# A change to a kernel

A Trainium2 kernel in raw Bass. Each change is traced through the code before it is run; then its result is given, and at the end why.

## The inputs

From the reference program:

~~~python
D_MODEL = 1024
BATCH = 1
SEQ = 1024
DEPTH = 1
D_MIX = D_MODEL
NSA_HEADS = 8
NSA_KV_HEADS = 2
NSA_HEAD_DIM = 64
NSA_WIDTH = NSA_HEADS * NSA_HEAD_DIM
NSA_KV_WIDTH = NSA_KV_HEADS * NSA_HEAD_DIM
CMP_LEN = 32
CMP_STRIDE = 16
CMP_HIDDEN = 2 * NSA_HEAD_DIM
SLC_BLOCK = 64
SLC_TOPN = 16
WINDOW = 512
Q_BLOCK = 128
HG_HEADS = 4
HG_KEY_DIM = 128
HG_VAL_DIM = 128
HG_WIDTH = HG_HEADS * HG_VAL_DIM
HG_CHUNK = 64
ROPE_THETA = 500000.0
ROT_DIM = NSA_HEAD_DIM // 4
D_FF = 4 * D_MODEL
EPS = 1e-6
NEG = -1e30
IN_SPLITS = (NSA_WIDTH, NSA_KV_WIDTH, NSA_KV_WIDTH, NSA_KV_WIDTH, NSA_KV_WIDTH,
             NSA_KV_WIDTH, NSA_KV_WIDTH, NSA_HEADS * 3,
             HG_HEADS * HG_KEY_DIM, HG_HEADS * HG_KEY_DIM, HG_WIDTH, HG_WIDTH)
D_IN = sum(IN_SPLITS)
kernel_name = 'hymba_nsa_hgrn2_block'
_drawn_inputs = setup_inputs
def setup_inputs(seed: int = 0) -> dict:
    key = jax.random.key(seed)
    ks = jax.random.split(key, 18)
    f32 = jnp.float32
    def w(k, shape, fan_in):
        return jax.random.normal(k, shape, f32) * fan_in ** -0.5
    def gain(k, shape):
        return 1.0 + 0.02 * jax.random.normal(k, shape, f32)
    L = DEPTH
    return {
        'x': jax.random.normal(ks[0], (BATCH, SEQ, D_MODEL), f32),
        'attn_norm': gain(ks[1], (L, D_MODEL)),
        'w_in': w(ks[2], (L, D_MODEL, D_IN), D_MODEL),
        'q_norm': gain(ks[3], (L, NSA_HEAD_DIM)),
        'k_norm': gain(ks[4], (L, NSA_HEAD_DIM)),
        'cmp_pe_k': 0.02 * jax.random.normal(ks[5], (L, CMP_LEN, NSA_HEAD_DIM), f32),
        'cmp_w1_k': w(ks[6], (L, CMP_LEN * NSA_HEAD_DIM, CMP_HIDDEN), CMP_LEN * NSA_HEAD_DIM),
        'cmp_w2_k': w(ks[7], (L, CMP_HIDDEN, NSA_HEAD_DIM), CMP_HIDDEN),
        'cmp_pe_v': 0.02 * jax.random.normal(ks[8], (L, CMP_LEN, NSA_HEAD_DIM), f32),
        'cmp_w1_v': w(ks[9], (L, CMP_LEN * NSA_HEAD_DIM, CMP_HIDDEN), CMP_LEN * NSA_HEAD_DIM),
        'cmp_w2_v': w(ks[10], (L, CMP_HIDDEN, NSA_HEAD_DIM), CMP_HIDDEN),
        'nsa_out_norm': gain(ks[11], (L, NSA_WIDTH)),
        'hgrn_lb': 0.5 * jax.random.normal(ks[12], (L + 1, HG_HEADS * HG_KEY_DIM), f32),
        'hgrn_out_norm': gain(ks[13], (L, HG_VAL_DIM)),
        'w_out': w(ks[14], (L, D_MIX, D_MODEL), D_MIX),
        'mlp_norm': gain(ks[15], (L, D_MODEL)),
        'w_mlp_in': w(ks[16], (L, D_MODEL, D_FF), D_MODEL),
        'w_mlp_out': w(ks[17], (L, D_FF, D_MODEL), D_FF),
    }
def setup_inputs(seed=0):
    import zlib
    import numpy as np
    out = dict(_drawn_inputs(seed))
    spreads = {}
    factors = {'attn_norm': 3.052,
     'q_norm': 7.249,
     'k_norm': 8.0,
     'cmp_pe_k': 47.903,
     'nsa_out_norm': 36.96,
     'hgrn_out_norm': 7.829,
     'mlp_norm': 11.148,
     'cmp_pe_v': 8.0}
    for name, (base, spread) in spreads.items():
        noise = np.random.default_rng([zlib.crc32(name.encode()), seed]).standard_normal(out[name].shape)
        drawn = base * np.exp(spread * noise) if base else spread * noise
        out[name] = __import__('jax').numpy.asarray(drawn.astype(out[name].dtype))
    for name, factor in factors.items():
        out[name] = (out[name] * factor).astype(out[name].dtype)
    return out
~~~

## The kernel

This version passes the check below. Parts that the changes do not touch are left out, as marked.

~~~python
import numpy as np
import concourse.bass as bass
from concourse import mybir
F32 = mybir.dt.float32
F32R = mybir.dt.float32r
BF16 = mybir.dt.bfloat16
I32 = mybir.dt.int32
ALU = mybir.AluOpType
ACT = mybir.ActivationFunctionType
AX = mybir.AxisListType.X
P = 128
S = 1024
D = 1024
NT = S // P
KC = D // P
NH, NG, DK = 8, 2, 64
HPG = NH // NG
CMP_LEN, CMP_STRIDE = 32, 16
NCMP = (S - CMP_LEN) // CMP_STRIDE + 1
NCP = NCMP + 1
WIN_T = 512 // P
HH = 4
FF = 4096
BW = 512
# ... lines 25 to 27 left out
NSAW = 1304
# ... lines 29 to 35 left out
def constants():
# ... lines 37 to 41 left out
    eye = np.eye(P, dtype=np.float32)
    masks = np.zeros((P, 3 * P), np.float32)
# ... lines 44 to 52 left out
    for n, b in enumerate(LEVELS):
        same = (i[:, None] // (2 * b)) == (i[None, :] // (2 * b))
        tree[:, n * P:(n + 1) * P] = same & (i[:, None] % (2 * b) < b) & (i[None, :] % (2 * b) >= b)
    tree[:, len(LEVELS) * P:] = np.eye(P)
    return {"c_rope": rope, "c_eye": eye, "c_masks": as_bf16(masks), "c_cmask": as_bf16(cmask),
            "c_valid": np.ascontiguousarray(valid), "c_tree": tree}
class Steps:
    def __init__(self, sem):
        self.sem, self.base, self.n = sem, 0, 0
    def mark(self, ins):
        self.n += 1
        return ins.then_inc(self.sem, 1)
# ... lines 65 to 68 left out
    def enter(self, trip, per):
        self.start, self.per = self.base + self.n, per
        self.base, self.n = trip * per + self.start, 0
    def leave(self, trips):
        assert self.n == self.per, (self.n, self.per)
        self.base, self.n = self.start + trips * self.per, 0
class Items:
    def __init__(self):
        self.items = []
        for hh in range(2):
            self.items.append(("cmp", hh, 0, []))
            for t in range(NT):
                self.items.append(("slc", hh, t, list(range(t + 1))))
                self.items.append(("win", hh, t, list(range(max(0, t - WIN_T), t + 1))))
        self.per_head = len(self.items) // 2
        self.groups, self.of = [], {}
        self.prep = {}
        self.order = []
        out = {}
        for j in range(-1, len(self.items)):
            if j == -1:
                self._prep(0)
            elif j == PREP_AT:
                self._prep(1)
            if j >= 0:
                kind, hh, t, tiles = self.items[j]
                n = 4 if kind == "cmp" else len(tiles)
                self.of[j] = []
                for g0 in range(0, n, 4):
                    self.of[j].append(len(self.groups))
                    self.groups.append(dict(item=j, first=g0, n=min(4, n - g0)))
        use_a = use_v = use_pt = 0
        for m, g in enumerate(self.groups):
            if g["item"] is None:
                g["act"], g["dve"] = True, True
            else:
                g["act"] = m % 2 == 0 or g["n"] <= 1
                g["dve"] = not g["act"]
                g["pt"] = use_pt % PT_SLOTS
                g["ptn"] = use_pt
                use_pt += 1
            use_a += g["act"]
# ... lines 111 to 126 stand in the diff
    at = {"small": 197376}
    base = (nc.sbuf_base + 31) // 32 * 32
    def sb(name, shape, dt, offset=None):
        if offset is None:
            n = 2 if dt == BF16 else 4
            for k in shape[1:]:
                n *= k
            n = (n + 31) // 32 * 32
            offset = at["small"]
            at["small"] += n
        return nc.alloc_sbuf_tensor_at(name, list(shape), dt, offset=base + offset)
    HT_H = sb("hT_high", [P, KC, S], F32R, 0)
    HT_L = sb("hT_low", [P, KC, S], F32R, 32768)
    RING = 4
# ... lines 141 to 143 left out
    NSA_AT, FM_AT, HV_AT = 90112, 131840, 164608
    nsa = sb("nsa", [P, NT, NSAW], F32, NSA_AT)
# ... lines 146 to 152 left out
    rtmp = sb("rope_products", [P, 4, 14 * 8], F32, HV_AT + 9216)
    hsum, hrs_a, hrs_t, hrstd = (sb(n, [P, NT, 20], F32, HV_AT + 11264 + 640 * i)
                                 for i, n in enumerate(("h_sums", "h_rsqrt_a", "h_rsqrt_t", "h_rstd")))
    w1 = sb("cmp_w1", [P, 2, CMP_LEN, P], F32, HV_AT)
    kcab = sb("cmp_tokens", [P, 2, S], F32)
# ... lines 158 to 168 stand in the diff
    hK0 = sb("hgrn_k0", [P, BW], F32, 16384)
    hQ = sb("hgrn_qd", [P, 2, BW], F32, 24576)
    hK = sb("hgrn_kd", [P, 2, BW], F32, 28672)
    hD = sb("hgrn_diff", [P, 2, BW], F32, 32768)
    hE = sb("hgrn_exp", [P, 2, BW], F32, 36864)
# ... lines 174 to 184 left out
    h1_H = sb("hidden_high", [P, 4, S], F32R, NSA_AT)
    h1_L = sb("hidden_low", [P, 4, S], F32R, NSA_AT + 16384)
# ... lines 187 to 191 left out
    eye = sb("eye", [P, P], F32)
# ... lines 193 to 203 left out
    coef = sb("coef", [P, 2, NT, 2], F32, 63776)
    cmx = sb("cmp_max", [P, 3, NT], F32, 63904)
# ... lines 206 to 211 left out
    ps = nc.alloc_psum_tensor("ps", [P, 8, BW], F32)
# ... lines 213 to 255 left out
    t_full = sem("t_full")
    t_act = sem("t_bank_emptied_by_act")
    t_dve = sem("t_bank_emptied_by_dve")
    qk_done = sem("qk_done")
    max_done = sem("max_done")
    exp_done = sem("exp_done")
    csum_done = sem("csum_done")
    pv_done = sem("pv_done")
    o_free = sem("o_free")
    att_step = sem("att_step")
# ... lines 266 to 317 left out
    def split_chunk(eng, n, n4, j, width=BW, first=False):
# ... lines 319 to 325 left out
        eng.tensor_tensor(w_low[:, s, 0:width], w_raw[:, s, 0:width],
                          w_high[:, s, 0:width].bitcast(F32), ALU.subtract).then_inc(w_split, 1)
    def three_passes(out_ap, a_hl, b_hl, first, last):
        ins = None
# ... lines 330 to 370 left out
    def high_rows(act, r, t):
        for j in range(2):
            n = 2 * t + j
            act.wait_ge(rowsT_done, 16 * r + n + 1)
            nc.scalar.activation(hT_slice(HT_H, j, t), bank4(n % 4), ACT.Copy).then_inc(rows_high, 1)
    def low_rows(dve, r, t):
        for j in range(2):
            n = 2 * t + j
            dve.wait_ge(rows_high, 16 * r + n + 1)
            nc.vector.tensor_tensor(hT_slice(HT_L, j, t), bank4(n % 4), hT_slice(HT_H, j, t).bitcast(F32),
                                    ALU.subtract).then_inc(rows_low, 1)
# ... lines 382 to 387 left out
    def root_act(act, bufs, width):
        sums, _, log, root = bufs
# ... lines 390 to 392 left out
        act.activation(root, log, ACT.Exp, scale=-0.5).then_inc(root_ready, 1)
    def root_dve(dve, bufs, width):
# ... lines 395 to 397 left out
        vnorm.mark(dve.tensor_scalar(a, sums, 1.0 / width, EPS, ALU.mult, ALU.add))
        vnorm.mark(dve.tensor_tensor(t, r, r, ALU.mult))
        vnorm.wait(dve)
        vnorm.mark(dve.tensor_tensor(t, t, a, ALU.mult))
        vnorm.wait(dve)
        vnorm.mark(dve.tensor_scalar(t, t, -0.5, 1.5, ALU.mult, ALU.add))
        vnorm.wait(dve)
        vnorm.mark(dve.tensor_tensor(r, r, t, ALU.mult))
        vnorm.wait(dve)
    hid2 = nsa[:, 0, KC0:KC0 + 2 * P]
    hid_e = nsa[:, 1, KC0:KC0 + P].rearrange("p (g n) -> p g n", g=NG)[:, :, 0:NCMP]
    hid_ps = ps[:, 5:7, 0:NCMP]
    pre_x = [fm[:, n // 4, 2 * (n % 4):2 * (n % 4) + 2, :, :].rearrange("p c h t -> p (c h t)") for n in range(8)]
    pre_e = [kcab[:, i, :] for i in range(2)]
    it = Items()
    def key_stack(tensor, m):
# ... lines 414 to 426 stand in the diff
            old = [u for u in it.groups if u.get("ptn") == n][0]
            eng.wait_ge(pv_done, ib + (old["item"] + 1))
    def tree_halves(ap, b):
        v = ap.rearrange("p (n c) -> p n c", c=2 * b)
        return v[:, :, 0:b], v[:, :, b:2 * b]
    def per_head(ap):
        return ap.rearrange("p (h t) -> p h t", h=HH)
    ngain = nsa[:, 0, KC0:KC0 + BW]
    hgain = nsa[:, 0, KW0:KW0 + P]
    eg = [nsa[:, 1 + i, KC0:KC0 + BW] for i in range(2)]
    junk_mix = [nsa[:, 5 + i, KC0:KC0 + BW] for i in range(2)]
    osq = [nsa[:, 3 + i, KC0:KC0 + BW] for i in range(2)]
# ... lines 439 to 442 left out
    with nc.Block() as block:
        @block.sync
        def _(sp):
            for t in range(NT):
                sp.dma_start(x_in[:, t, :], x[0, t * P:(t + 1) * P, :]).then_inc(x_loaded[t], 16)
            for j in range(KC):
                load_chunk(sp, 0, j, w_in0[j * P:(j + 1) * P, 2 * BW:NSAW], TAIL, first=j < RING)
            for pair, col0 in enumerate((0, HQ0, HI0)):
                if pair == 2:
                    sp.wait_ge(prep_done, 1)
                    for kv, w in enumerate((cmp_w1_k, cmp_w1_v)):
                        for a in range(2):
                            sp.dma_start(w1[a * DK:(a + 1) * DK, kv, :, :], w[0].rearrange("(j d) h -> d j h", d=DK))\
                                .then_inc(c2_loaded, 16)
                with sp.Fori(0, 2) as i:
                    n = (i + (1 + 2 * pair)) * KC
                    for j in range(KC):
                        load_chunk(sp, n, j, w_in0[j * P:(j + 1) * P, bass.ds(i * BW + col0, BW)])
# ... lines 461 to 470 stand in the diff
                        sp.wait_ge(st_ready, NT + 1)
                        for t in range(NT):
                            sp.dma_start(x1[:, t, :], x[0, t * P:(t + 1) * P, :]).then_inc(x2_loaded, 16)
                    load_chunk(sp, W_OUT_AT, blk * KC + k, w_out[0, k * P:(k + 1) * P, blk * BW:(blk + 1) * BW])
            sp.wait_ge(rows_ready, 2 * NT)
            sp.dma_start(gain2[:], mlp_norm[0].partition_broadcast(P)).then_inc(g2_loaded, 16)
            with sp.Fori(0, NF) as i:
                for j in range(KC):
                    load_chunk(sp, i * 16 + MLP_AT, j, w_mlp_in[0, j * P:(j + 1) * P, bass.ds(i * BW, BW)])
                for j in range(KC):
                    half, fc = divmod(j, 4)
                    load_chunk(sp, i * 16 + MLP_AT, KC + j,
                               w_mlp_out[0, bass.ds(i * BW + fc * P, P), half * BW:(half + 1) * BW])
            for t in range(NT):
                sp.wait_ge(res_out, 16 * (NF + 1) - NT + t + 1)
                sp.dma_start(out[0, t * P:(t + 1) * P, :], x1[:, t, :]).then_inc(out_sent, 16)
            sp.wait_ge(out_sent, 16 * NT)
        @block.gpsimd
        def _(pool):
# ... lines 490 to 492 left out
            for j in range(KC):
                split_chunk(pool, 0, 0, j, TAIL, first=j < RING)
            for pair in range(3):
                with pool.Fori(0, 2) as i:
                    for j in range(KC):
                        split_chunk(pool, (i + (1 + 2 * pair)) * KC, (i + (1 + 2 * pair)) * 2, j)
# ... lines 499 to 501 left out
            for n in range(4):
                if n >= 2:
                    pool.wait_ge(t_full, 2 * (n - 1))
                col = (KS0, KW0)[n // 2] + (n % 2) * DK
                stage_head(n, n % 2, nsa[:, :, col:col + DK])
# ... lines 507 to 513 stand in the diff
            pool.memset(hone[:], 1.0).then_inc(fill_set, 1)
            pool.memset(hA[:], 0.0).then_inc(fill_set, 1)
            pool.memset(hQ[:, :, :], 0.0).then_inc(fill_set, 1)
            pool.memset(hK[:, :, :], 0.0).then_inc(fill_set, 1)
            pool.wait_ge(fill_set, 1)
            pool.memset(hone[:].rearrange("p (n t) -> p n t", t=P)[:, :, 0:1], 0.0).then_inc(fill_set, 1)
            for n in range(4):
                f2 = fm[:, 1, 2 * n:2 * n + 2, :, :].rearrange("p c h t -> p (c h t)")
                pool.tensor_scalar(hk[:, 2 * n:2 * n + 2, :].rearrange("p c x -> p (c x)"), f2, -1.0, 1.0,
                                   ALU.mult, ALU.add).then_inc(k_done, 1)
            pool.wait_ge(bc_done, 4)
            with pool.Fori(0, NT) as c:
                bc = fm[:, 1, bass.ds(c, 1), :, :].rearrange("p a h t -> p (a h t)")
                k_c = hk[:, bass.ds(c, 1), :].rearrange("p a x -> p (a x)")
                def keys(n):
# ... lines 529 to 536 left out
                    pool.tensor_tensor(tree_halves(hK[:, n % 2, :], LEVELS[n])[0], tree_halves(k_c, LEVELS[n])[0],
                                       tree_halves(hE[:, n % 2, :], LEVELS[n])[0], ALU.mult).then_inc(kk_ready, 1)
# ... lines 539 to 554 left out
                pool.tensor_tensor(hKd[:], k_c, hEe[:, 1, :], ALU.mult).then_inc(kd_ready, 1)
# ... lines 556 to 561 left out
        def _(act):
# ... lines 563 to 584 left out
            def evacuate(b, blk, dst):
# ... lines 586 to 589 left out
                act.activation(dst, ps[:, b, 0:dst.shape[-1]] if len(dst.shape) == 2 else
                               ps[:, b, :].rearrange("p (c t) -> p c t", t=P), ACT.Copy).then_inc(proj_out, 1)
# ... lines 592 to 596 left out
            for t in range(NT):
# ... lines 598 to 601 left out
                act.activation(sq[:, t % 2, :], nsa[:, t, 0:NHEADCOL * DK], ACT.Square).then_inc(sq_ready, 1)
            act.activation(gates[:, :, :], nsa[:, :, GT0:NSAW], ACT.Exp, scale=-1.0).then_inc(gates_exp, 1)
            act.wait_ge(sq_summed, NT)
            root_act(act, head_bufs, DK)
            with act.Fori(0, 2) as i:
                for b in range(8):
                    c, half = divmod(b, 2)
                    evacuate(b, i + 3, fm[:, bass.ds(i, 1), 4 * half:4 * half + 4, c, :].rearrange("p a c t -> p (a c) t"))
            act.wait_ge(smallT, 1)
            act.activation(peT[:, :, :].rearrange("p a j -> p (a j)"), ps[:, 0, 0:2 * CMP_LEN], ACT.Copy).then_inc(smallT_out, 1)
            act.activation(lb[:, 0:2, :].rearrange("p a h -> p (a h)"), ps[:, 0, 64:64 + 2 * HH], ACT.Copy).then_inc(smallT_out, 1)
            act.wait_ge(hid_step, 3)
            act.activation(lb[:, 2:4, :], lb[:, 2:4, :], ACT.Exp).then_inc(lb_exp, 1)
            for kv in range(2):
                act.wait_ge(hid_full, kv + 1)
                act.activation(hid_e, hid_ps, ACT.Exp, scale=-1.0).then_inc(hid_exp, 1)
                act.wait_ge(cmp_full, kv + 1)
                if kv == 0:
                    act.activation(kc_H[:, :, :].rearrange("p g n -> p (g n)"), ps[:, 0, 0:P], ACT.Copy).then_inc(cmp_high, 1)
            act.wait_ge(pool_set, 2)
            for a in range(2):
                act.activation(vc[a * DK:(a + 1) * DK, a, :, :].rearrange("p g d -> p (g d)"),
                               ps[a * DK:(a + 1) * DK, 7, 0:P], ACT.Copy).then_inc(cmp_high, 1)
            for n in range(8):
                if n >= 2:
                    act.wait_ge(pre_done, n - 1)
                else:
                    act.wait_ge(proj_out, 40)
                act.activation(pre_e[n % 2], pre_x[n], ACT.Exp, scale=-1.0).then_inc(pre_exp, 1)
            with act.Fori(0, 2) as i:
                for t in range(NT):
# ... lines 633 to 664 stand in the diff
                    for m in it.of[j]:
                        if it.groups[m]["act"]:
# ... lines 667 to 675 stand in the diff
            act.wait_ge(o_free, 72)
            for n in range(4):
                f2 = fm[:, 1, 2 * n:2 * n + 2, :, :].rearrange("p c h t -> p (c h t)")
                if n >= 2:
                    act.wait_ge(bc_done, n - 1)
                act.activation(hlf[:, n % 2, :], f2, ACT.Ln).then_inc(ln_done, 1)
            with act.Fori(0, NT) as c:
                bc = fm[:, 1, bass.ds(c, 1), :, :].rearrange("p a h t -> p (a h t)")
                for n, b in enumerate(LEVELS):
# ... lines 685 to 689 left out
                    act.activation(e2, d2, ACT.Exp).then_inc(e_half, 1)
                    act.activation(e1, d1, ACT.Exp, scale=-1.0).then_inc(e_ready, 1)
                act.wait_ge(st_ready, c + 1)
                act.activation(hEe[:, 0, :], bc, ACT.Exp).then_inc(eb_ready, 1)
                act.wait_ge(de_ready, c + 1)
                act.activation(hEe[:, 1, :], hDe[:], ACT.Exp).then_inc(ee_ready, 1)
                act.wait_ge(KT_full, c + 1)
                act.activation(hKT[:], ps[:, 3, :], ACT.Copy).then_inc(KT_ready, 1)
                act.wait_ge(st_full, c + 1)
                act.activation(hv[:, 0, bass.ds(c, 1), :].rearrange("p a x -> p (a x)"), ps[:, 2, :], ACT.Copy)\
# ... lines 700 to 702 left out
            for t in range(NT):
                if t >= 2:
                    act.wait_ge(ysum_ready, t - 1)
                act.activation(junk_mix[t % 2], nsa[:, t, 0:BW], ACT.Square, accum_out=ssq[:, t:t + 1]).then_inc(ysum_ready, 1)
# ... lines 707 to 711 left out
                act.activation(eg[t % 2], hv[:, 1, t, :], ACT.Exp, scale=-1.0).then_inc(eg_ready, 1)
# ... lines 713 to 728 left out
            with act.Fori(0, NF) as i:
                def high(b):
                    act.wait_ge(sqd, i * 8 + (b + 1))
                    c, half = divmod(b, 2)
                    act.activation(h1_H[:, c, half * BW:(half + 1) * BW], relu2[:, b % 4, :], ACT.Copy).then_inc(h_high, 1)
# ... lines 734 to 743 left out
        def _(dve):
            dve.wait_ge(c_loaded, 16 * NCONST)
            def rows(t):
                if t >= 2:
                    dve.wait_ge(rowsT_done, 2 * (t - 1))
                dve.scalar_tensor_tensor(row[:, t % 2, :], x_in[:, t, :], rstd[:, t:t + 1], gain_row[:],
                                         ALU.mult, ALU.mult).then_inc(rows_ready, 1)
# ... lines 751 to 757 left out
            for t in range(NT):
                dve.wait_ge(sq_ready, t + 1)
                dve.tensor_reduce(hsum[:, t, 0:NHEADCOL],
                                  sq[:, t % 2, :].rearrange("p (h d) -> p h d", d=DK), AX, ALU.add).then_inc(sq_summed, 1)
# ... lines 762 to 816 left out
            for kv in range(2):
# ... lines 818 to 836 left out
                dve.tensor_tensor(hid2.rearrange("p (g a n) -> p g a n", g=NG, a=2)[:, :, :, 0:NCMP],
                                  hid_ps.unsqueeze(2).to_broadcast([P, NG, 2, NCMP]),
                                  hid_e.unsqueeze(2).to_broadcast([P, NG, 2, NCMP]), ALU.mult).then_inc(hid_ready, 1)
                if kv == 0:
                    dve.wait_ge(cmp_high, 1)
                    dve.tensor_tensor(kc_L[:, :, :].rearrange("p g n -> p (g n)"), ps[:, 0, 0:P],
                                      kc_H[:, :, :].rearrange("p g n -> p (g n)").bitcast(F32), ALU.subtract).then_inc(cmp_low, 1)
            pr = Steps(pre_step)
            for n in range(8):
                e = pre_e[n % 2]
                dve.wait_ge(pre_exp, n + 1)
                pr.mark(dve.tensor_scalar(e, e, 1.0, None, ALU.add))
                pr.wait(dve)
                pr.mark(dve.reciprocal(e, e))
                pr.wait(dve)
                if n < 4:
                    dve.tensor_tensor(pre_x[n], pre_x[n], e, ALU.mult).then_inc(pre_done, 1)
                else:
                    for c in range(2):
                        x3 = pre_x[n][:, c * BW:(c + 1) * BW].rearrange("p (h t) -> p h t", t=P)
                        e3 = e[:, c * BW:(c + 1) * BW].rearrange("p (h t) -> p h t", t=P)
                        pr.mark(dve.tensor_tensor(x3, e3, lb[:, 1, :].unsqueeze(2).to_broadcast([P, HH, P]), ALU.mult))
                        pr.wait(dve)
                        ins = dve.tensor_tensor(x3, x3, lb[:, 0, :].unsqueeze(2).to_broadcast([P, HH, P]), ALU.add)
# ... lines 861 to 867 stand in the diff
                i = g * 2 + pr
                tb, ab, vb, ib = i * len(it.groups) + 8, i * it.n_act + 8, i * it.n_dve + 8, i * len(it.items)
                def prep(hh):
# ... lines 871 to 877 stand in the diff
                    if kind != "cmp":
                        sv = scores_view(j)
# ... lines 880 to 886 stand in the diff
                                      cmx[:, 0, :].unsqueeze(2).to_broadcast([P, NT, NCP]), ALU.subtract).then_inc(max_done, 1)
                def finalize(j):
# ... lines 889 to 895 stand in the diff
                        y = nsa[:, :, bass.ds(ycol, DK)]
                        at_.mark(dve.reciprocal(cmx[:, 2, :], cmx[:, 1, :]))
                        at_.wait(dve)
                        at_.mark(dve.tensor_tensor(cmx[:, 2, :], cmx[:, 2, :],
# ... lines 900 to 906 stand in the diff
                    c = coef[:, hh, t, :]
                    dve.wait_ge(exp_done, ib + (j + 1))
                    at_.mark(dve.reciprocal(c, rsums[:, hh, t, :]))
                    at_.wait(dve)
# ... lines 911 to 943 stand in the diff
                    at_.enter(g * 2 + pr, 2 * (3 + 3 * NT))
                    att_dve(g, pr)
            at_.leave(4)
            dve.wait_ge(fill_set, 5)
            dve.wait_ge(t_full, 8 + 4 * len(it.groups))
            dve.memset(hst[:], 0.0).then_inc(st_ready, 1)
            for n in range(4):
# ... lines 951 to 953 left out
                dve.tensor_tensor_scan(f2, hone[:], hlf[:, n % 2, :], 0.0, ALU.mult, ALU.add).then_inc(bc_done, 1)
# ... lines 955 to 957 left out
            with dve.Fori(0, NT) as c:
                sst.enter(c, HH - 1)
                q_c = fm[:, 0, bass.ds(c, 1), :, :].rearrange("p a h t -> p (a h t)")
                def merge(u):
# ... lines 962 to 965 left out
                    dve.copy_predicated(per_head(hA[:]), tree[:, u, :].unsqueeze(1).to_broadcast([P, HH, P]),
                                        per_head(ps[:, u % 2, :])).then_inc(A_merged, 1)
                dve.wait_ge(st_ready, c + 1)
                for n, b in enumerate(LEVELS):
# ... lines 970 to 972 left out
                    dve.tensor_tensor(tree_halves(hQ[:, n % 2, :], b)[1], tree_halves(q_c, b)[1],
                                      tree_halves(hE[:, n % 2, :], b)[1], ALU.mult).then_inc(q_ready, 1)
# ... lines 975 to 977 left out
                dve.tensor_tensor(hQe[:], q_c, hEe[:, 0, :], ALU.mult).then_inc(qe_ready, 1)
# ... lines 979 to 989 left out
            for t in range(NT):
# ... lines 991 to 1000 left out
                dve.tensor_tensor(gt, gt, eg[t % 2], ALU.mult).then_inc(mg_ready, 1)
# ... lines 1002 to 1004 left out
            for t in range(NT):
# ... lines 1006 to 1013 left out
                dve.tensor_tensor(row2[:, t % 2, BW:D], o, hv[:, 1, t, :], ALU.mult).then_inc(rows_ready, 1)
# ... lines 1015 to 1017 left out
            def add_banks(full, count, used, half):
                for t in range(NT):
# ... lines 1020 to 1024 left out
                    dve.tensor_tensor(xs, ps[:, t, :], xs, ALU.add).then_inc(res_out, 1)
# ... lines 1026 to 1029 left out
            for g in range(2):
                root_dve(dve, cols_of(48 + 4 * g, 52 + 4 * g), D)
                for t in range(4 * g, 4 * g + 4):
# ... lines 1033 to 1036 left out
                    dve.scalar_tensor_tensor(row2[:, t % 2, :], x1[:, t, :], rstd[:, 48 + t:49 + t], gain2[:],
                                             ALU.mult, ALU.mult).then_inc(rows_ready, 1)
# ... lines 1039 to 1041 left out
            with dve.Fori(0, NF) as i:
# ... lines 1043 to 1048 left out
                for b in range(8):
                    dve.wait_ge(m1_out, i * 8 + (b + 1))
                    dve.tensor_tensor(relu2[:, b % 4, :], relu[:, b % 4, :], relu[:, b % 4, :], ALU.mult).then_inc(sqd, 1)
# ... lines 1052 to 1057 left out
        def _(pe):
# ... lines 1059 to 1061 left out
            def compress_pe(pe):
# ... lines 1063 to 1066 left out
                nc.tensor.transpose(ps[:, 0, 64:64 + 2 * HH], lb_rows[:], eye[0:2 * HH, 0:2 * HH]).then_inc(smallT, 1)
# ... lines 1068 to 1116 left out
            for m in range(8):
# ... lines 1118 to 1120 left out
                if m >= 2:
                    pe.wait_ge(t_dve, m - 1)
                stack_half(pe, m, n % 2, half)
            pe.wait_ge(m_loaded, 32)
            def att_pe(g, pr):
                i = g * 2 + pr
                ab, vb, ib = i * it.n_act + 8, i * it.n_dve + 8, i * len(it.items)
                def bank_free(m):
                    if m < 2:
                        pe.wait_ge(t_act, ab)
                        pe.wait_ge(t_dve, vb)
                        return
                    u = it.groups[m - 2]
                    if u["act"]:
                        pe.wait_ge(t_act, ab + u["act_after"])
                    if u["dve"]:
                        pe.wait_ge(t_dve, vb + u["dve_after"])
                def prep(hh):
                    pe.wait_ge(stage_ready, i * 2 + (4 + hh + 1))
                    for half, m in enumerate(it.prep[hh]):
                        bank_free(m)
# ... lines 1142 to 1148 stand in the diff
                        for t in range(NT):
                            o = ps[:, s_, t * NCP:(t + 1) * NCP]
                            for k_ in (kc_H, kc_L):
                                ins = nc.tensor.matmul(o, QT[:, hh, t * P:(t + 1) * P],
                                                       k_[:, bass.ds(g, 1), :].rearrange("p a n -> p (a n)"),
                                                       start=False, stop=t == NT - 1 and k_ is kc_L, skip_group_check=True)
                        ins.then_inc(qk_done, 1)
                        return
                    br = int(kind == "win")
                    w = max(2, len(tiles)) * P
                    nb = 1 if w <= BW else 2
                    mask_at = {(nb - 1, len(tiles) * P // nb - P): 1}
                    if br and t >= WIN_T:
# ... lines 1162 to 1168 stand in the diff
                                                   k_[:, br, bass.ds(g, 1), tiles[0] * P + b * (w // nb):tiles[0] * P + (b + 1) * (w // nb)]
# ... lines 1170 to 1176 stand in the diff
                    pe.wait_ge(exp_done, ib + (j + 1))
                    for m in it.of[j]:
# ... lines 1179 to 1192 stand in the diff
                            pe.wait_ge(t_act, ab + u["act_after"])
                        else:
                            pe.wait_ge(t_dve, vb + u["dve_after"])
                        for q in range(u["n"]):
                            lhs = pT[:, u["pt"], q * P:(q + 1) * P]
# ... lines 1198 to 1220 stand in the diff
            with pe.Fori(0, NG) as g:
                with pe.Fori(0, 2) as pr:
                    att_pe(g, pr)
            pe.wait_ge(bc_done, 4)
            with pe.Fori(0, NT) as c:
                def product(u, lhs, rhs):
                    for h in range(HH):
                        ins = nc.tensor.matmul(ps[:, u % 2, h * P:(h + 1) * P], lhs(h), rhs(h), start=True, stop=True)
# ... lines 1229 to 1237 left out
                product(7, lambda h: hK0[:, h * P:(h + 1) * P],
                        lambda h: fm[:, 0, bass.ds(c, 1), h, :].rearrange("p a t -> p (a t)"))
                pe.wait_ge(kd_ready, c + 1)
                for h in range(HH):
                    ins = nc.tensor.transpose(ps[:, 3, h * P:(h + 1) * P], hKd[:, h * P:(h + 1) * P], eye[:])
# ... lines 1243 to 1266 left out
            with pe.Fori(0, NF) as i:
# ... lines 1268 to 1270 left out
                for j in range(KC):
                    half, fc = divmod(j, 4)
                    s_ = (KC + j) % RING
# ... lines 1274 to 1291 left out
def kernel(**inputs):
# ... lines 1293 to 1300 left out
    for name, a in data.items():
        arrays[f"in_{name}_dram"] = a
        args.append(nc.dram_tensor(f"in_{name}_dram", a.shape, _mybir.dt.from_np(a.dtype), kind="ExternalInput").ap())
# ... lines 1304 to 1307 left out
~~~

## The check

Each version is built for the chip and then run in the instruction-level simulator with its race detector on. The run must end, and the outputs must be finite and agree with the reference within bounds. A version can fail by a data race, a semaphore race, a deadlock, NaN or inf, wrong values, a read of memory that it has not written, or a refusal by the build. The simulator fills memory that was never written with NaN and refuses most reads of bytes that still belong to an earlier tile. The race detector takes semaphore waits and drains, with what follows from them, as order. Queue order serves between TensorE's matmuls and transposes, except in the row-tile case below; on another engine it does not order a compute instruction's write after an earlier compute instruction's read, whatever the distance. It also counts as data races, when nothing orders them, two engines on one PSUM bank and 32-partition quadrant, reads included; two matmuls from different row tiles of one tiling mode into one bank and quadrant; and two Pool instructions in which different Q7 cores both read or both write the same 16 partitions, the cores being counted from each operand's start partition. A wait on an engine's compute instruction covers its earlier compute instructions. Most reads of SBUF or PSUM bytes last written under another tensor's name are refused, padding included.

## Change 1, to the kernel above

~~~diff
--- before.py
+++ after.py
@@ -111,16 +111,37 @@
             use_v += g["dve"]
             g["act_after"], g["dve_after"] = use_a, use_v
         self.n_act, self.n_dve, self.n_pt = use_a, use_v, use_pt
+        self.place()
         assert use_pt % PT_SLOTS == 0 and len(self.groups) % 2 == 0
-    def alloc(self, j):
-        kind, hh, t, _ = self.items[j]
-        return 9 * hh + (0 if kind == "cmp" else 1 + t)
+    def place(self):
+        last = [-1] * S_BANKS
+        self.banks, self.before = [], []
+        for j, (kind, _, _, tiles) in enumerate(self.items):
+            choices = [[b] for b in range(S_BANKS)] if len(tiles) <= 4 else [[b, b + 1] for b in range(S_BANKS - 1)]
+            mine = min(choices, key=lambda c: (any(self.output_near(last[b], j) for b in c), max(last[b] for b in c)))
+            self.banks.append(mine)
+            self.before.append([last[b] for b in mine if last[b] >= 0])
+            for b in mine:
+                last[b] = j
+    def output_near(self, u, j):
+        near = u >= 0 and self.items[u][0] == "cmp" and j < u + AHEAD + 3
+        return near
+    def pair(self, j):
+        hh, k = divmod(j, self.per_head)
+        return NT * hh + (k - 1) // 2
+    def pair_end(self, n):
+        return (NT + 1) * (n // NT) + 2 + n % NT
     def _prep(self, hh):
         self.prep[hh] = [len(self.groups), len(self.groups) + 1]
         for half in range(2):
             self.groups.append(dict(item=None, hh=hh, half=half, n=4))
 PREP_AT = 9
-PT_SLOTS = 5
+PT_SLOTS = 10
+P_SLOTS = 4
+AHEAD = 3
+S_BANKS = 4
+T_BANK = 4
+O_BANK = 6
 def program(nc, x, attn_norm, w_in, q_norm, k_norm, cmp_pe_k, cmp_w1_k, cmp_w2_k, cmp_pe_v, cmp_w1_v,
             cmp_w2_v, nsa_out_norm, hgrn_lb, hgrn_out_norm, w_out, mlp_norm, w_mlp_in, w_mlp_out,
             c_rope, c_eye, c_masks, c_cmask, c_valid, c_tree, out):
@@ -158,11 +179,11 @@
     KS_H = sb("k_high", [P, 2, NG, S], F32R, 0)
     KS_L = sb("k_low", [P, 2, NG, S], F32R, 16384)
     QT = sb("q_stack", [P, 2, S], F32R, 32768)
-    probs = sb("probs", [P, 2, S], F32, 40960)
-    pT = sb("probs_T", [P, PT_SLOTS, BW], F32, 49152)
+    probs = sb("probs", [P, P_SLOTS, S], F32, 65536)
+    pT = sb("probs_T", [P, PT_SLOTS, BW], F32, 40960)
     masks = sb("masks", [P, 3 * P], BF16, 61440)
     cmask = sb("cmask", [P, NT * NCP], BF16, 62464)
-    cdiff = sb("cmp_diff", [P, BW], F32, 59392)
+    cdiff = sb("cmp_diff", [P, BW], F32, 81920)
     stage = sb("stage", [P, 2, NT, 2, DK], F32, 197376)
     hk = sb("hgrn_k", [P, NT, BW], F32, 0)
     hlf = sb("hgrn_logf", [P, 2, 2 * BW], F32, 16384)
@@ -414,13 +435,13 @@
         return tensor[:, m // 4, (m // 2) % 2, (m % 2) * BW:(m % 2 + 1) * BW]
     def stack_half(pe, m, slot, half):
         for q in range(4):
-            ins = nc.tensor.transpose(ps[:, 4 + m % 2, q * P:(q + 1) * P],
+            ins = nc.tensor.transpose(ps[:, T_BANK + m % 2, q * P:(q + 1) * P],
                                       stage[:, slot, 4 * half + q, :, :].rearrange("p a d -> p (a d)"), eye[:])
         ins.then_inc(t_full, 1)
     def scores_view(j):
         w = len(it.items[j][3]) * P
-        b = 2 * (j % 2)
-        return ps[:, b, 0:w] if w <= BW else ps[:, b:b + 2, 0:w // 2]
+        b = it.banks[j]
+        return ps[:, b[0], 0:w] if w <= BW else ps[:, b[0]:b[0] + 2, 0:w // 2]
     def pt_free(eng, m, ib):
         n = it.groups[m]["ptn"] - PT_SLOTS
         if n >= 0:
@@ -461,10 +482,10 @@
             sp.wait_ge(w_used, 8 * len(blocks))
             sp.dma_start(masks[:], c_masks.bitcast(BF16)).then_inc(m_loaded, 16)
             sp.dma_start(cmask[:], c_cmask.bitcast(BF16)).then_inc(m_loaded, 16)
+            sp.wait_ge(o_free, 72)
             for blk in range(2):
                 for k in range(KC):
                     if blk == 0 and k == RING:
-                        sp.wait_ge(o_free, 72)
                         sp.dma_start(tree[:, :, :].rearrange("p n t -> p (n t)"), c_tree).then_inc(t_loaded, 16)
                         sp.dma_start(ngain, nsa_out_norm[0].partition_broadcast(P)).then_inc(g_loaded, 16)
                         sp.dma_start(hgain, hgrn_out_norm[0].partition_broadcast(P)).then_inc(g_loaded, 16)
@@ -507,7 +528,9 @@
             with pool.Fori(0, NG) as g:
                 with pool.Fori(0, 2) as pr:
                     for hh in range(2):
-                        pool.wait_ge(t_full, (g * 2 + pr) * len(it.groups) + (6 + 2 * hh))
+                        done = it.prep[hh][1] + 1
+                        per = -(-(2 * len(it.groups) + done + 2 - 2 * hh) // 3)
+                        pool.wait_ge(t_full, (g * 2 + pr) * per + (6 + 2 * hh))
                         stand_alone(pool)
                         stage_head(None, hh, nsa[:, :, bass.ds(g * 256 + pr * 128 + hh * DK, DK)])
             pool.wait_ge(o_free, 72)
@@ -633,32 +656,33 @@
                     evacuate(t, i + 5, hv[:, bass.ds(i, 1), t, :].rearrange("p a c -> p (a c)"))
             for m in range(8):
                 act.wait_ge(t_full, m + 1)
-                act.activation(key_stack(KS_H, m), ps[:, 4 + m % 2, :], ACT.Copy).then_inc(t_act, 1)
+                act.activation(key_stack(KS_H, m), ps[:, T_BANK + m % 2, :], ACT.Copy).then_inc(t_act, 1)
             def att_act(g, pr):
                 i = g * 2 + pr
                 tb, ab, ib = i * len(it.groups) + 8, i * it.n_act + 8, i * len(it.items)
                 def prep(hh):
                     for half, m in enumerate(it.prep[hh]):
                         act.wait_ge(t_full, tb + (m + 1))
-                        act.activation(QT[:, hh, half * BW:(half + 1) * BW], ps[:, 4 + m % 2, :], ACT.Copy).then_inc(t_act, 1)
+                        act.activation(QT[:, hh, half * BW:(half + 1) * BW], ps[:, T_BANK + m % 2, :], ACT.Copy).then_inc(t_act, 1)
                 def exponentials(j):
                     kind, hh, t, tiles = it.items[j]
                     act.wait_ge(max_done, ib + (j + 1))
-                    act.wait_ge(t_full, tb + (it.of[j - 2][-1] + 1 if j >= 2 else 0))
+                    act.wait_ge(t_full, tb + (it.of[j - P_SLOTS][-1] + 1 if j >= P_SLOTS else 0))
                     if kind == "cmp":
-                        act.activation(probs[:, j % 2, 0:BW], cdiff[:], ACT.Exp).then_inc(exp_done, 1)
+                        act.activation(probs[:, j % P_SLOTS, 0:BW], cdiff[:], ACT.Exp).then_inc(exp_done, 1)
                         return
-                    if j in (2, it.per_head + 2):
+                    if j in (P_SLOTS, it.per_head + P_SLOTS):
                         act.wait_ge(csum_done, i * 2 + (hh + 1))
                     sv = scores_view(j)
                     w = len(tiles) * P
-                    o = probs[:, j % 2, 0:w]
+                    o = probs[:, j % P_SLOTS, 0:w]
                     if len(sv.shape) == 3:
                         o = o.rearrange("p (a b) -> p a b", a=2)
                     act.activation(o, sv, ACT.Exp, bias=negmax[:, j:j + 1],
                                    accum_out=rsums[:, hh, t, int(kind == "win"):int(kind == "win") + 1]).then_inc(exp_done, 1)
                 prep(0)
                 exponentials(0)
+                exponentials(1)
                 for j in range(len(it.items)):
                     if j == PREP_AT:
                         prep(1)
@@ -667,9 +691,9 @@
                             act.wait_ge(t_full, tb + (m + 1))
                             pt_free(act, m, ib)
                             n = it.groups[m]["n"] * P
-                            act.activation(pT[:, it.groups[m]["pt"], 0:n], ps[:, 4 + m % 2, 0:n], ACT.Copy).then_inc(t_act, 1)
-                    if j + 1 < len(it.items):
-                        exponentials(j + 1)
+                            act.activation(pT[:, it.groups[m]["pt"], 0:n], ps[:, T_BANK + m % 2, 0:n], ACT.Copy).then_inc(t_act, 1)
+                    if j + 2 < len(it.items):
+                        exponentials(j + 2)
             with act.Fori(0, NG) as g:
                 with act.Fori(0, 2) as pr:
                     att_act(g, pr)
@@ -861,7 +885,7 @@
                         ins.then_inc(pre_done, 1) if c else pr.mark(ins)
             for m in range(8):
                 dve.wait_ge(t_act, m + 1)
-                dve.tensor_tensor(key_stack(KS_L, m), ps[:, 4 + m % 2, :], key_stack(KS_H, m).bitcast(F32),
+                dve.tensor_tensor(key_stack(KS_L, m), ps[:, T_BANK + m % 2, :], key_stack(KS_H, m).bitcast(F32),
                                   ALU.subtract).then_inc(t_dve, 1)
             at_ = Steps(att_step)
             def att_dve(g, pr):
@@ -871,7 +895,7 @@
                     for half, m in enumerate(it.prep[hh]):
                         dve.wait_ge(t_act, ab + it.groups[m]["act_after"])
                         q = QT[DK:P, hh, half * BW:(half + 1) * BW]
-                        dve.tensor_tensor(q, ps[DK:P, 4 + m % 2, :], q.bitcast(F32), ALU.subtract).then_inc(t_dve, 1)
+                        dve.tensor_tensor(q, ps[DK:P, T_BANK + m % 2, :], q.bitcast(F32), ALU.subtract).then_inc(t_dve, 1)
                 def maximum(j):
                     kind, hh, t, tiles = it.items[j]
                     dve.wait_ge(qk_done, ib + (j + 1))
@@ -880,7 +904,7 @@
                         dve.tensor_reduce(negmax[:, j:j + 1], sv, AX if len(sv.shape) == 2 else mybir.AxisListType.XY,
                                           ALU.max, negate=True).then_inc(max_done, 1)
                         return
-                    sv = ps[:, 2 * (j % 2), :].rearrange("p (t n) -> p t n", n=NCP)
+                    sv = ps[:, it.banks[j][0], :].rearrange("p (t n) -> p t n", n=NCP)
                     at_.mark(dve.tensor_reduce(cmx[:, 0, :], sv, AX, ALU.max))
                     at_.wait(dve)
                     dve.tensor_tensor(cdiff[:].rearrange("p (t n) -> p t n", n=NCP), sv,
@@ -889,7 +913,6 @@
                     kind, hh, t, tiles = it.items[j]
                     head3 = g * 12 + pr * 6 + 3 * hh
                     ycol = g * 256 + pr * 128 + hh * DK
-                    bank = 6 + it.alloc(j) % 2
                     if kind == "slc":
                         return
                     if kind == "cmp":
@@ -900,7 +923,7 @@
                                                    gates[:, :, bass.ds(head3, 1)].rearrange("p t a -> p (t a)"), ALU.mult))
                         at_.wait(dve)
                         dve.wait_ge(pv_done, ib + (j + 1))
-                        dve.tensor_tensor(y, ps[:, bank, :].rearrange("p (t d) -> p t d", d=DK),
+                        dve.tensor_tensor(y, ps[:, it.banks[j][0], :].rearrange("p (t d) -> p t d", d=DK),
                                           cmx[:, 2, :].unsqueeze(2).to_broadcast([P, NT, DK]), ALU.mult).then_inc(o_free, 1)
                         return
                     y = nsa[:, t, bass.ds(ycol, DK)]
@@ -911,33 +934,35 @@
                     at_.mark(dve.tensor_tensor(c, c, gates[:, t, bass.ds(head3 + 1, 2)], ALU.mult))
                     at_.wait(dve)
                     dve.wait_ge(pv_done, ib + (j + 1))
-                    dve.wait_ge(o_free, i * 18 + (hh * 9 + 1 + t))
-                    at_.mark(dve.scalar_tensor_tensor(y, ps[:, bank, 0:DK], coef[:, hh, t, 0:1], y, ALU.mult, ALU.add))
+                    dve.wait_ge(o_free, i * 18 + (hh * 9 + 1))
+                    o_bank = O_BANK + it.pair(j) % 2
+                    at_.mark(dve.scalar_tensor_tensor(y, ps[:, o_bank, 0:DK], coef[:, hh, t, 0:1], y, ALU.mult, ALU.add))
                     at_.wait(dve)
-                    dve.scalar_tensor_tensor(y, ps[:, bank, DK:2 * DK], coef[:, hh, t, 1:2], y, ALU.mult, ALU.add)\
+                    dve.scalar_tensor_tensor(y, ps[:, o_bank, DK:2 * DK], coef[:, hh, t, 1:2], y, ALU.mult, ALU.add)\
                         .then_inc(o_free, 1)
                 prep(0)
                 maximum(0)
+                maximum(1)
                 for j in range(len(it.items)):
                     if j == PREP_AT:
                         prep(1)
-                    if j + 1 < len(it.items):
-                        maximum(j + 1)
+                    if j + 2 < len(it.items):
+                        maximum(j + 2)
                     kind, hh, t, tiles = it.items[j]
                     if kind == "cmp":
                         dve.wait_ge(exp_done, ib + (j + 1))
-                        dve.tensor_reduce(cmx[:, 1, :], probs[:, j % 2, 0:BW].rearrange("p (t n) -> p t n", n=NCP),
+                        dve.tensor_reduce(cmx[:, 1, :], probs[:, j % P_SLOTS, 0:BW].rearrange("p (t n) -> p t n", n=NCP),
                                           AX, ALU.add).then_inc(csum_done, 1)
                     for m in it.of[j]:
                         if it.groups[m]["dve"]:
                             dve.wait_ge(t_full, tb + (m + 1))
                             pt_free(dve, m, ib)
                             n = it.groups[m]["n"] * P
-                            dve.tensor_copy(pT[:, it.groups[m]["pt"], 0:n], ps[:, 4 + m % 2, 0:n]).then_inc(t_dve, 1)
-                    if j:
-                        if it.items[j - 1][0] == "cmp":
-                            dve.wait_ge(csum_done, i * 2 + (it.items[j - 1][1] + 1))
-                        finalize(j - 1)
+                            dve.tensor_copy(pT[:, it.groups[m]["pt"], 0:n], ps[:, T_BANK + m % 2, 0:n]).then_inc(t_dve, 1)
+                    if j >= 2:
+                        if it.items[j - 2][0] == "cmp":
+                            dve.wait_ge(csum_done, i * 2 + (it.items[j - 2][1] + 1))
+                        finalize(j - 2)
                 finalize(len(it.items) - 1)
             with dve.Fori(0, NG) as g:
                 with dve.Fori(0, 2) as pr:
@@ -1142,7 +1167,13 @@
                         stack_half(pe, m, hh, half)
                 def scores(j):
                     kind, hh, t, tiles = it.items[j]
-                    s_ = 2 * (j % 2)
+                    banks = it.banks[j]
+                    s_ = banks[0]
+                    for u in it.before[j]:
+                        if u > j - AHEAD:
+                            pe.wait_ge(exp_done, ib + (u + 1))
+                        if it.items[u][0] == "cmp":
+                            pe.wait_ge(o_free, i * 18 + (it.items[u][1] * 9 + 1))
                     if kind == "cmp":
                         pe.wait_ge(t_dve, vb + it.groups[it.prep[hh][1]]["dve_after"])
                         nc.tensor.matmul(ps[:, s_, :], masks[:, 0:P], cmask[:], start=True, stop=False, skip_group_check=True)
@@ -1162,7 +1193,7 @@
                         mask_at[(0, 0)] = 2
                     ms = [(b, c, k) for (b, c), k in mask_at.items()]
                     for b in range(nb):
-                        o = ps[:, s_ + b, 0:w // nb]
+                        o = ps[:, banks[b], 0:w // nb]
                         mine = [(c, k) for bb, c, k in ms if bb == b]
                         for n, k_ in enumerate((KS_H, KS_L)):
                             ins = nc.tensor.matmul(o, QT[:, hh, t * P:(t + 1) * P],
@@ -1170,7 +1201,7 @@
                                                    .rearrange("p a n -> p (a n)"),
                                                    start=n == 0, stop=n == 1 and not mine, skip_group_check=True)
                         for q, (c, k) in enumerate(mine):
-                            ins = nc.tensor.matmul(ps[:, s_ + b, c:c + P], masks[:, 0:P], masks[:, k * P:(k + 1) * P],
+                            ins = nc.tensor.matmul(ps[:, banks[b], c:c + P], masks[:, 0:P], masks[:, k * P:(k + 1) * P],
                                                    start=False, stop=q == len(mine) - 1, skip_group_check=True)
                     ins.then_inc(qk_done, 1)
                 def transposes(j):
@@ -1179,14 +1210,13 @@
                         bank_free(m)
                         u = it.groups[m]
                         for q in range(u["n"]):
-                            ins = nc.tensor.transpose(ps[:, 4 + m % 2, q * P:(q + 1) * P],
-                                                      probs[:, j % 2, (u["first"] + q) * P:(u["first"] + q + 1) * P], eye[:])
+                            ins = nc.tensor.transpose(ps[:, T_BANK + m % 2, q * P:(q + 1) * P],
+                                                      probs[:, j % P_SLOTS, (u["first"] + q) * P:(u["first"] + q + 1) * P], eye[:])
                         ins.then_inc(t_full, 1)
                 def outputs(j):
                     kind, hh, t, tiles = it.items[j]
-                    a = it.alloc(j)
-                    if kind != "win" and a >= 2:
-                        pe.wait_ge(o_free, i * 18 + (a - 1))
+                    if kind == "slc" and it.pair(j) >= 2:
+                        pe.wait_ge(o_free, i * 18 + it.pair_end(it.pair(j) - 2))
                     for m in it.of[j]:
                         u = it.groups[m]
                         if u["act"]:
@@ -1198,23 +1228,24 @@
                             if kind == "cmp":
                                 for half in range(2):
                                     t2 = 2 * q + half
-                                    ins = nc.tensor.matmul(ps[:, 6 + a % 2, t2 * DK:(t2 + 1) * DK], lhs,
+                                    ins = nc.tensor.matmul(ps[:, it.banks[j][0], t2 * DK:(t2 + 1) * DK], lhs,
                                                            vc[:, half, bass.ds(g, 1), :].rearrange("p a d -> p (a d)"),
                                                            start=True, stop=True)
                             else:
                                 n = u["first"] + q
                                 c, v0 = (DK, VW0) if kind == "win" else (0, VS0)
-                                ins = nc.tensor.matmul(ps[:, 6 + a % 2, c:c + DK], lhs, nsa[:, tiles[n], bass.ds(g * DK + v0, DK)],
+                                ins = nc.tensor.matmul(ps[:, O_BANK + it.pair(j) % 2, c:c + DK], lhs, nsa[:, tiles[n], bass.ds(g * DK + v0, DK)],
                                                        start=n == 0, stop=n == len(tiles) - 1)
                     ins.then_inc(pv_done, 1)
                 prep(0)
-                scores(0)
+                for j in range(AHEAD):
+                    scores(j)
                 for j in range(len(it.items)):
                     if j == PREP_AT:
                         prep(1)
-                    if j + 1 < len(it.items):
-                        scores(j + 1)
                     transposes(j)
+                    if j + AHEAD < len(it.items):
+                        scores(j + AHEAD)
                     if j:
                         outputs(j - 1)
                 outputs(len(it.items) - 1)
~~~

### Trace

**1. Hunks in order.**
- `Items`: `alloc` goes; `place`, `output_near`, `pair` and `pair_end` come. PT_SLOTS goes from 5 to 10, and P_SLOTS 4, AHEAD 3, S_BANKS 4, T_BANK 4, O_BANK 6 are new.
- SBUF: `probs` to 65536 with 4 slots, `pT` to 40960 with 10 slots, `cdiff` to 81920.
- `stack_half`, `scores_view`: T_BANK and `it.banks`.
- sync: `o_free` 72 is waited for before the w_out loads.
- pool: new `t_full` threshold for staging.
- ACT: probs modulo 4, exponentials two ahead.
- DVE: maxima two ahead, finalize two behind, cmp output in its score bank, shorter `o_free` wait.
- PE: scores three ahead with bank waits, transposes first, O banks by pair.

**2. SBUF places.** `pT` takes 10*2048 = 20480 bytes, 40960 to 61440, exactly up to `masks`; `QT` ends at 32768+8192 = 40960. `probs` takes 16384 bytes, 65536 to 81920, and `cdiff` 2048, to 83968, below NSA_AT 90112. The ring's allocations are left out; `hT_low` ends at 65536, so the weight ring plausibly lies in this gap. Does the attention then overwrite live weights? SP waits `w_used` for all blocks before loading the masks, and PE waits `m_loaded` 32 before attention, so earlier ring use is over. The w_out loads now follow `sp.wait_ge(o_free, 72)`; before, the first four preceded it. 72 = 4 trips * 18, the last being `finalize(33)`, which waited for the last `pv_done`, behind all transposes and exponentials. Closed by the moved wait.

**3. Bank placement by hand.** Items per head: cmp 0, slc t at 1+2t, win t at 2+2t; 17 per head. Banks: j0:0, j1:1, j2:2, j3:3, j4:1, j5:2. At j6 `output_near(0,6)` is 6<6, false, so bank 0. Then j7:3, j8:1, j9:[2,3], j10:[0,1], alternating to j16:[0,1]. j17 (cmp): bank 2, before 15. j18:3, j19:0, j20:1, j21:3, j22:0, j23:2 (23<23 false), j24:1, j25:3, j26:[0,1], j27:[2,3], alternating to j33:[2,3]. The cmp banks are reused only at u+6.

**4. Score bank reuse.** Is an old reader ordered before new scores? For u ≤ j-3, `transposes(u)` has already waited `exp_done` for u+1 on PE, and each exponential follows `max_done`. For u > j-3 the new wait does it; j9 waits for u=7, j26 for u=24. For u cmp, PE waits `o_free` i*18+1 or i*18+10: hh 0 gives 1+8 = 9, the second cmp is the tenth. `outputs(0)` writes bank 0 after `exp_done`, which follows both DVE reads of the scores. At a new trip `before` holds nothing for first uses, but `transposes(33)` waited for the last exponential of the old trip. In trip 0, `bank_free` waits t_act 8 and t_dve 8, behind the earlier evacuations. Closed.

**5. Output banks.** Pair p uses bank 6+p%2. A slc with p ≥ 2 waits `pair_end(p-2)`: p=2 waits 2 (cmp, win 0); p=8 waits `pair_end(6)` = 8; p=10 waits 11. These match DVE's finalize order. Pairs 0 and 1 of the next trip wait for nothing here, but `scores(0)` waits that trip's prep on `t_dve`, which lies after `finalize(33)`. The win's start flag clears the bank's bits, yet the slc group is complete and its data stays: the Trainium skill's PSUM page says only bits are cleared. Closed.

**6. Circular waits?** PE loop k: transposes(k), scores(k+3), outputs(k-1). ACT: copies k, exp(k+2). DVE: max(k+2), copies k, finalize(k-2).
- transposes(k) needs exp(k), in ACT loop k-2, and max(k), in DVE loop k-2; scores(k) was in PE loop k-3.
- scores(k+3) waits at most for exp(k+1), since the nearest predecessor is two items back; that is in ACT loop k-1.
- scores(6) in PE loop 3 needs finalize(0) in DVE loop 2, which needs scores(4) and outputs(0), both in PE loop 1. scores(23) in loop 20 needs finalize(17) in DVE loop 19, likewise issued.
- outputs(slc j) in PE loop j+1 needs finalize(j-3), in DVE loop j-1. Already possible.
- prep(1) is at 9 on all three engines, before item 9's groups, and before scores(17) in loop 14.
No cycle is found.

**7. pT and probs slots.** Groups per head: 1+12+12 = 25, so 50 in all; 50%10 = 0 and 54 is even, so the assertion holds. The tenth earlier group belongs to an item about five back, whose outputs are issued well before. Across trips, writers wait a new `t_full`, behind PE's `outputs(33)`. probs slot j%4 waits transposes(j-4); for j<4 the wait is `t_full >= tb`, all of the old trip. The DVE sum of cmp is a further reader: slots 0 and 1 are next written at j=4 and 21, exactly where `csum_done` is waited for. Every column transposed lies inside the w columns just written. Closed.

**8. Pool staging earlier.** Nine groups precede prep(1), so `done` is 2 and 13. per = ceil(112/3) = 38 and ceil(121/3) = 41. Thresholds for hh 0: 6, 44, 82, 120; the last readers of slot 0 give 10, 64, 118 for trips 1 to 3. For hh 1: 8, 49, 90, 131 against 21, 75, 129. Always enough. PE reaches prep(0) of trip i at 8+54i = 62, 116, 170, above the thresholds, so no hang. The columns staged are of the next trip, while DVE writes y only in columns of the current one. The insides of `stand_alone` and `stage_head` are left out.

**9. DVE reordering.** Loop ends with finalize(31); 32 is slc and returns; finalize(33) follows. Marks remain 3 per cmp and 3 per win, twice, matching 2*(3+3*8) = 54. Does the shorter `o_free` wait lose an order? y is per t and needs only the cmp write; coef is per t, and its rewrite a trip later follows several waits on later DVE instructions. `cmx[:,2]` is rewritten at finalize(17), after win waits on `o_free` i*18+1. `cdiff` and `cmx[:,0]` at max(17) follow DVE's wait for exp 0, which follows both uses. `negmax` a trip later follows `exp_done` 34. Closed.

**10. Weighing.** No fault is found in the printed lines. The riskiest access is the cmp output inside a score bank that later scores overwrite; `pe.wait_ge(o_free, ...)` with placement six items on closes it. The next is probs over the ring area, closed by the moved SP wait. Remaining doubt lies in left-out lines. The forecast is a pass.

Verdict before the run: it passes the check (chance of passing: 87 in 100).

### Result

The version passed the check.

## Why change 1 passed

A near version failed with a data race:

~~~text
PsumBankConflict: PSUM bank conflict (core 0): DVE READ(ps) and the earlier PE WRITE(ps) both use PSUM bank 7, partitions 0-31, and nothing orders them: the earlier instruction is PE instruction #1674 and engine DVE is only synchronized with PE instructions through #1663.
Prior Instruction I-5644 :  PE Matmult out=[dt.float32@ps_set+3712:[[4096, 128], [1, 64]]] in=[dt.float32@nsa_54_set:R[PE_tmp_5642][[10432, 128], [1, 64]], dt.float32@probs_T_73_set+2048:[[5120, 128], [1, 128]]] start_tensor_calc=False stop_tensor_calc=True tile_size=(128, 128) tile_position=(0, 0)  update:S[pv_done]++1
[cut]
~~~

From that version to this one (the hunks that bear on the fault; 3 others are left out):

~~~diff
--- before.py
+++ after.py
@@ -141,7 +140,7 @@
 P_SLOTS = 4
 AHEAD = 3
-S_BANKS = 5
-T_BANK = 5
-O_BANK = 7
+S_BANKS = 4
+T_BANK = 4
+O_BANK = 6
 def program(nc, x, attn_norm, w_in, q_norm, k_norm, cmp_pe_k, cmp_w1_k, cmp_w2_k, cmp_pe_v, cmp_w1_v,
             cmp_w2_v, nsa_out_norm, hgrn_lb, hgrn_out_norm, w_out, mlp_norm, w_mlp_in, w_mlp_out,
@@ -937,8 +936,8 @@
                     dve.wait_ge(pv_done, ib + (j + 1))
                     dve.wait_ge(o_free, i * 18 + (hh * 9 + 1))
-                    o0 = it.pair(j) % 4 * 2 * DK
-                    at_.mark(dve.scalar_tensor_tensor(y, ps[:, O_BANK, o0:o0 + DK], coef[:, hh, t, 0:1], y, ALU.mult, ALU.add))
+                    o_bank = O_BANK + it.pair(j) % 2
+                    at_.mark(dve.scalar_tensor_tensor(y, ps[:, o_bank, 0:DK], coef[:, hh, t, 0:1], y, ALU.mult, ALU.add))
                     at_.wait(dve)
-                    dve.scalar_tensor_tensor(y, ps[:, O_BANK, o0 + DK:o0 + 2 * DK], coef[:, hh, t, 1:2], y, ALU.mult, ALU.add)\
+                    dve.scalar_tensor_tensor(y, ps[:, o_bank, DK:2 * DK], coef[:, hh, t, 1:2], y, ALU.mult, ALU.add)\
                         .then_inc(o_free, 1)
                 prep(0)
@@ -1217,6 +1216,6 @@
                 def outputs(j):
                     kind, hh, t, tiles = it.items[j]
-                    if kind == "slc" and it.pair(j) >= 4:
-                        pe.wait_ge(o_free, i * 18 + it.pair_end(it.pair(j) - 4))
+                    if kind == "slc" and it.pair(j) >= 2:
+                        pe.wait_ge(o_free, i * 18 + it.pair_end(it.pair(j) - 2))
                     for m in it.of[j]:
                         u = it.groups[m]
@@ -1236,6 +1235,5 @@
                                 n = u["first"] + q
                                 c, v0 = (DK, VW0) if kind == "win" else (0, VS0)
-                                c += it.pair(j) % 4 * 2 * DK
-                                ins = nc.tensor.matmul(ps[:, O_BANK, c:c + DK], lhs, nsa[:, tiles[n], bass.ds(g * DK + v0, DK)],
+                                ins = nc.tensor.matmul(ps[:, O_BANK + it.pair(j) % 2, c:c + DK], lhs, nsa[:, tiles[n], bass.ds(g * DK + v0, DK)],
                                                        start=n == 0, stop=n == len(tiles) - 1)
                     ins.then_inc(pv_done, 1)
~~~

The easiest place to break is a win's `finalize` on DVE, which reads an output bank while PE already writes the next pair. `o_bank = O_BANK + it.pair(j) % 2` keeps them apart: DVE reads pair p in one of banks 6 and 7 while PE writes pair p+1 in the other. Pair p+2 returns to p's bank only after `pe.wait_ge(o_free, i * 18 + it.pair_end(it.pair(j) - 2))`, and `pair_end` gives the position of that win's increment (2 for pair 0, 11 for pair 8).

The near version put four pairs side by side in bank 7 (`O_BANK = 7`, `it.pair(j) % 4 * 2 * DK`) and waited only for the pair four back. That protects columns, not the bank. Its message shows a PE write at element 3712, which is bank 7, column 128, the slc half of a pair with remainder 1. A DVE read of bank 7 was synchronized only through #1663, before #1674. The reader was likely the `finalize` of another pair; the message does not name its line.

The deciding rule is stated by the check and the message: two engines on one PSUM bank and 32-partition quadrant need an order, reads included. The Trainium skill's PSUM page says the same of the chip, at disjoint columns too.

The trace in hindsight. The forecast was right. Step 5 decided it, with the pair banks and the `pair_end` waits; step 10 ranked the cmp output in a score bank as riskier, while the near run broke at the pair outputs.

Three false details, none affecting the verdict. Step 6: "outputs(slc j) in PE loop j+1 needs finalize(j-3)"; for pairs 8 and 9 (items 18 and 20) the win two pairs back is four items earlier, because the second cmp lies between, so the wait is met sooner still. Step 7: "belongs to an item about five back"; the distance runs from five (item 14 to 9) to ten (item 26 to 16), all safely earlier. Step 8: "Nine groups precede prep(1)"; eleven do, two of prep(0) and nine of items 0 to 8, and 13 for `done` is right.

Step 2 guessed the weight ring's place, and step 8 left the insides of `stand_alone` and `stage_head` open; the pass settles both for the simulator.

To carry over. When PSUM outputs are regrouped so that one engine evacuates a result while TensorE writes the next, check order per bank and quadrant, not per column. Confirm that the wait before each reuse reaches the last reader of that bank.
